# A change to a kernel

A Trainium2 kernel in Tile. Each change is traced through the code before it is run; then its result is given, and at the end why.

## The inputs

From the reference program:

~~~python
D_MODEL = 1024
BATCH = 1
SEQ = 1024
DEPTH = 1
N_META = 16
D_CONV = D_MODEL
CONV_WIDTH = 31
HG_HEADS = 8
HG_DK = 128
HG_DV = D_MODEL // HG_HEADS
D_HK = HG_HEADS * HG_DK
D_HV = HG_HEADS * HG_DV
CHUNK = 64
EPS = 1e-6
SPLIT_SIZES = (D_CONV, D_CONV, D_CONV, D_HK, D_HK, D_HV, D_HV, D_MODEL, D_MODEL)
D_IN = D_CONV * 3 + D_HK * 2 + D_HV * 2 + D_MODEL * 2
_first_inputs = first_inputs
_narrow_inputs = first_inputs
LEFT_CHUNKS = 8
BAND = (LEFT_CHUNKS + 1) * CHUNK
ATT_HEAD_DIM = 64
ATT_HEADS = D_MODEL // 128
ATT_WIDTH = ATT_HEADS * ATT_HEAD_DIM
REL_CLIP = 128
CONV_CH = D_MODEL // 4
CONV_K = 3
SG_WIDTH = D_MODEL // 4
SG_GROUPS = 4
SG_GROUP_DIM = SG_WIDTH // SG_GROUPS
SG_BLOCK = 128
GROUP_DIM = 64
MIX_WIDTH = ATT_WIDTH + CONV_CH + SG_WIDTH
N_GROUPS = MIX_WIDTH // GROUP_DIM
IN_WIDTH = 3 * ATT_WIDTH + 3 * CONV_CH + 2 * SG_WIDTH
D_FF = 4 * D_MODEL
_first_inputs_2 = second_inputs
_narrow_inputs_2 = second_inputs
D_MIX = D_MODEL
OFF_Q = 0
def setup_inputs(seed=0):
    out = dict(first_inputs(seed))
    for name, value in second_inputs(seed + 1).items():
        if name != "x":
            out[name + "_2"] = value
    for name, value in third_inputs(seed + 2).items():
        if name != "x":
            out[name + "_3"] = value
    return out
def setup_inputs(seed=0):
    import zlib
    import numpy as np
    out = dict(_drawn_inputs(seed))
    spreads = {}
    factors = {'rel_bias_2': 2.765}
    for name, (base, spread) in spreads.items():
        noise = np.random.default_rng([zlib.crc32(name.encode()), seed]).standard_normal(out[name].shape)
        drawn = base * np.exp(spread * noise) if base else spread * noise
        out[name] = __import__('jax').numpy.asarray(drawn.astype(out[name].dtype))
    for name, factor in factors.items():
        out[name] = (out[name] * factor).astype(out[name].dtype)
    return out
~~~

## The kernel

This version passes the check below. Parts that the changes do not touch are left out, as marked.

~~~python
from contextlib import ExitStack
import numpy as np
import concourse.bass as bass
from concourse import mybir
F32 = mybir.dt.float32
F32R = mybir.dt.float32r
I32 = mybir.dt.int32
AF = mybir.ActivationFunctionType
ALU = mybir.AluOpType
AX = mybir.AxisListType
PSUM = bass.MemoryType.PSUM
DRAM = bass.MemoryType.DRAM
T = 1024
NM = 16
TM = T + NM
KT = 8
OPS = ("P1", "P2", "P5", "P6", "P7", "P4", "P3")
HALF = 512
XA = NM + HALF
SLOT = 4 * (14 + TM)
WN = 8 * 264
WSPLIT = 4
ALPHA = 2.0 ** 0.25
T2 = ((0, HALF), (HALF, HALF))
NEG = -1e30
VEC_SIZES = (
# ... lines 27 to 31 left out
VECS = {}
NV = 0
# ... lines 34 to 36 left out
class Body:
    def __init__(self, ctx, tc, ins, out):
# ... lines 39 to 41 left out
        self.const = e(tc.tile_pool(name="const", bufs=1))
        self.wp = e(tc.tile_pool(name="wp", bufs=2))
        self.hs = e(tc.tile_pool(name="hs", bufs=8))
        self.dr = e(tc.tile_pool(name="dr", bufs=1, space=DRAM))
        self.psd = e(tc.tile_pool(name="psd", bufs=4, space=PSUM))
        self.pss = e(tc.tile_pool(name="pss", bufs=4, space=PSUM))
        self.wk = e(tc.tile_pool(name="wk", bufs=2))
        nc = self.nc
        c = self.const
        self.vecs = c.tile([128, NV], F32, name="vecs")
        self.ones = c.tile([128, 128], F32, name="ones")
        nc.vector.memset(self.ones, 1.0)
        self.eps6 = c.tile([128, 1], F32, name="eps6")
        nc.vector.memset(self.eps6, 1e-6)
        self.eps5 = c.tile([128, 1], F32, name="eps5")
        nc.vector.memset(self.eps5, 1e-5)
        self.one1 = c.tile([128, 1], F32, name="one1")
        nc.vector.memset(self.one1, 1.0)
    def phase(self, name, bufs=2):
        self.end_phase()
        self.ph = ExitStack()
        self.pw = self.ph.enter_context(self.tc.tile_pool(name="pw" + name, bufs=bufs))
        return self.pw
    def end_phase(self):
        if getattr(self, "ph", None) is not None:
            self.ph.close()
        self.ph = None
    def hp(self):
        return self.tc.high_priority(3000)
    def vec(self, name, j=None, n=1):
        o, k = VECS[name]
        if j is None:
            return self.vecs[:, o:o + k]
        return self.vecs[:, o + j:o + j + n]
    def slot(self, shape, dt=F32, name="slot"):
        return self.hs.tile(shape, dt, tag="slot", name=name)
    def halves(self, name, dt=F32):
        return [self.slot([128, KT, HALF], dt, name=f"{name}{j}") for j in range(2)]
    def wload(self, parts=1):
        ap = self.wq.pop(0)
        n = ap.shape[-1]
        raw = self.wp.tile([128, WN], F32, tag="wraw", name="wraw", bufs=1)[:, :n]
        for o in range(0, n, n // parts):
            self.nc.sync.dma_start(out=raw[:, o:o + n // parts], in_=ap[:, o:o + n // parts])
        return raw, *(self.wp.tile([128, WN], F32R, tag=tag, name=tag)[:, :n] for tag in ("whi", "wlo"))
    def wsplit(self, w, parts=range(WSPLIT)):
        n = w[0].shape[-1] // WSPLIT
        for o in parts:
            self.split(*(a[:, n * o:n * o + n] for a in w))
    def wnext(self, priority=400):
        if not self.wq:
            return
        with self.tc.high_priority(priority):
            w = self.wload()
            self.wsplit(w)
        self.wready.append(w[1:])
    def wget(self, ahead=True):
        if not self.wready:
            self.wnext()
        r = self.wready.pop(0)
        if ahead:
            self.wnext()
        return r
    def split(self, src, hi, lo):
        self.nc.scalar.copy(out=hi, in_=src)
        self.nc.vector.tensor_tensor(out=lo, in0=src, in1=hi.bitcast(F32), op=ALU.subtract)
    def mm3(self, ps, w, x, first, last):
        mm = self.nc.tensor.matmul
        mm(ps, w[0], x[0], start=first, stop=False)
        mm(ps, w[0], x[1], start=False, stop=False)
        mm(ps, w[1], x[0], start=False, stop=last)
    def psum_d(self):
        return self.psd.tile([128, 512], F32, tag="d", name="psd")
    def psum_s(self):
        return self.pss.tile([128, 512], F32, tag="s", name="pss")
    def dense(self, w, f, x, t0=0, n=HALF, kt=KT, ks=None):
        ps = self.psum_d()[:, :n]
        v = [a.rearrange("p (f k c) -> p f k c", k=kt, c=128) for a in w]
        ks = list(ks or range(kt))
        for k in ks:
            y = x(k) if callable(x) else [a[:, k] for a in x]
            self.mm3(ps, [a[:, f, k] for a in v], [a[:, t0:t0 + n] for a in y], k == ks[0], k == ks[-1])
        return ps
    def dense_tok(self, w, x, t0, n=128):
        nf = w[0].shape[-1] // 8
        ps = self.psum_d()[:n, :nf]
        if nf == 256:
            v = [a.rearrange("p (f k c) -> p k f c", k=KT, c=128) for a in w]
        else:
            v = [a.rearrange("p (k c) -> p k c", k=KT) for a in w]
        for k in range(KT):
            self.mm3(ps, [a[:, k, t0:t0 + n] for a in x], [a[:, k] for a in v], k == 0, k == KT - 1)
        return ps
    def colsum(self, src, lhsT=None):
        ps = self.psum_s()[:, :src.shape[-1]]
        self.nc.tensor.matmul(ps, self.ones if lhsT is None else lhsT, src, start=True, stop=True)
        return ps
    def rstd(self, dst, src, scale, eps):
        self.nc.scalar.activation(out=dst, in_=src, func=AF.Sqrt, scale=scale, bias=eps[:dst.shape[0]])
        self.nc.vector.reciprocal(out=dst, in_=dst)
        return dst
    def t(self, tag="t", n=512, dt=F32):
        return self.wk.tile([128, XA], dt, tag=tag, name=tag, bufs=1 if tag == "acc" else 2)[:, :n]
    def p(self, tag, n=TM, **kw):
        return self.pw.tile([128, n], F32, tag=tag, name=tag, **kw)
    def squares(self, c, scale=None, add=None):
        V, S = self.nc.vector, self.nc.scalar
        acc = None
        for k in range(KT):
            x = c(k) if callable(c) else c[:, k]
            sq = self.t("acc" if k == 0 else "t", x.shape[-1])
            kw = {} if scale is None else {"scale": scale[:, k:k + 1]}
            S.activation(out=sq, in_=x, func=AF.Square, **kw)
            if k:
                (add or V).tensor_tensor(out=acc, in0=acc, in1=sq, op=ALU.add)
            else:
                acc = sq
        return acc
    def columns(self, acc):
        n = acc.shape[-1]
        ps = self.psum_s()
        for i, t in enumerate(range(0, n, 128)):
            m = min(128, n - t)
            self.nc.tensor.matmul(ps[:m, i:i + 1], acc[:, t:t + m], self.ones[:, 0:1], start=True, stop=True)
        return ps[:, 0:i + 1]
    def row(self, col, n=None):
        n = n or 128 * col.shape[-1]
        ps = self.psum_s()[:, :n]
        for i, t in enumerate(range(0, n, 128)):
            m = min(128, n - t)
            self.nc.tensor.matmul(ps[:, t:t + m], col[:m, i:i + 1].to_broadcast([m, 128]), self.ident[:m, :m], start=True, stop=True)
        return ps
    def head_wide(self, col):
        wide = self.t("r")
        self.nc.scalar.copy(out=wide.rearrange("p (m c) -> p m c", c=64), in_=col.unsqueeze(2).to_broadcast([128, 8, 64]))
        return wide
    def head_rows(self, wide):
        ps = self.psum_s()
        for m in range(4):
            c = slice(128 * m, 128 * m + 128)
            self.nc.tensor.matmul(ps[:, c], wide[:, c], self.ident, start=True, stop=True)
        return ps
    def col(self):
        return self.wk.tile([128, 4], F32, tag="col", name="col", bufs=8)
    def split_scaled(self, src, scale, hi, lo):
        self.nc.scalar.activation(out=hi, in_=src, func=AF.Copy, scale=scale)
        self.nc.vector.scalar_tensor_tensor(out=lo, in0=src, scalar=scale, in1=hi.bitcast(F32), op0=ALU.mult, op1=ALU.subtract)
    def layernorm_T(self, c, eps, tag="t"):
        V, S = self.nc.vector, self.nc.scalar
        acc = self.t("acc")
        V.tensor_tensor(out=acc, in0=c(0), in1=c(1), op=ALU.add)
        for k in range(2, KT):
            V.tensor_tensor(out=acc, in0=acc, in1=c(k), op=ALU.add)
        mu = self.col()
        S.activation(out=mu, in_=self.columns(acc), func=AF.Copy, scale=1.0 / 1024)
        mu = self.row(mu)
        acc = self.t("acc")
        for k in range(KT):
            V.tensor_tensor(out=c(k), in0=c(k), in1=mu, op=ALU.subtract)
            sq = acc if k == 0 else self.t(tag)
            S.activation(out=sq, in_=c(k), func=AF.Square)
            if k:
                V.tensor_tensor(out=acc, in0=acc, in1=sq, op=ALU.add)
        r = self.row(self.rstd(self.col(), self.columns(acc), 1.0 / 1024, eps))
        for k in range(KT):
            V.tensor_tensor(out=c(k), in0=c(k), in1=r, op=ALU.mult)
    def split_halves(self, src, name, shape=None):
        Y = []
        for hf in range(2):
            y = [self.slot([128, KT, HALF], F32R, name=f"{name}{hf}{j}") for j in range(2)]
            for k in range(KT):
                self.split(src(hf, k), y[0][:, k], y[1][:, k])
            Y.append(y)
        return Y
    def order(self):
        i = self.i
        W = i["w_in"]
# ... lines 219 to 228 left out
        W = i["w_in_2"]
# ... lines 230 to 236 left out
    def run(self):
        nc = self.nc
        self.x0 = [self.slot([128, KT, n], name="xf") for n in (XA, HALF)]
        self.ident = self.const.tile([128, 128], F32, name="ident")
        def load(hf, u):
            n = self.x0[hf].shape[-1] // 2
            for k in range(0, KT, 4):
                t = XA * hf + n * u
                nc.sync.dma_start(out=self.x0[hf][:, k:k + 4, n * u:n * u + n], in_=self.i["xT"][:, k:k + 4, t:t + n])
        with self.hp():
            o = VECS["lb0"][0]
            nc.sync.dma_start(out=self.vecs[:, o:o + 16], in_=self.i["vecs"][:, o:o + 16])
            load(0, 0)
            nc.sync.dma_start(out=self.ident, in_=self.i["ident"])
            self.lb = self.bounds()
            self.wq, self.wready = self.order(), []
            self.w0 = self.wload(2)
            self.wready.append(self.w0[1:])
        load(0, 1)
        for j in (slice(0, o), slice(o + 16, NV)):
            nc.sync.dma_start(out=self.vecs[:, j], in_=self.i["vecs"][:, j])
        load(1, 0)
        load(1, 1)
        H = self.block1()
        self.block3(*self.block2(H))
        self.end_phase()
    def out_proj(self, Y, w_name, ks, res, alpha, post, start=None, each=None):
        V = self.nc.vector
        H, kept = [], {}
        for hf in range(2):
# ... lines 267 to 269 left out
            for p in (2, 3, 1, 0) if hf else range(4):
                w = kept[p] if p in kept else self.wget(hf == 1 or p < 3)
                if hf == 0 and p > 1:
                    kept[p] = w
                for j in range(2):
                    kt = 2 * p + j
                    xr = self.t("xr")
                    with self.hp():
                        self.nc.gpsimd.dma_start(out=xr, in_=res(hf, kt))
                    ps = self.dense(w, j, Y[hf], ks=ks)
                    with self.hp():
                        if alpha is None:
                            V.tensor_tensor(out=h[:, kt], in0=ps, in1=xr, op=ALU.add)
                        else:
                            V.scalar_tensor_tensor(out=h[:, kt], in0=xr, scalar=alpha, in1=ps, op0=ALU.mult, op1=ALU.add)
                    if each is not None:
                        each(hf, kt, h[:, kt])
                if hf == 1 and p == 2:
                    self.wnext()
            if post is not None:
                post(hf, h)
            H.append(h)
        return H
    def mlp_up(self, B, H, up, late=None):
        nc = self.nc
        V, S, PE = nc.vector, nc.scalar, nc.tensor
        self.phase("m", 4)
        hd = self.dr.tile([128, 4, 7, 4, HALF], F32, name="hd")
        def activate(dst, src=None):
            S.activation(out=dst, in_=dst if src is None else src, func=AF.Relu)
            S.activation(out=dst, in_=dst, func=AF.Square)
            return dst
        def store(p, name, src):
            nc.gpsimd.dma_start(out=hd[:, p // 4, OPS.index(name), p % 4], in_=src)
        def sums(p, b11, b12, b21, b22):
            t2, t3, t4 = (self.p("v", HALF) for _ in range(3))
            V.tensor_tensor(out=t3, in0=b22, in1=b12, op=ALU.subtract)
            V.tensor_tensor(out=b12, in0=b12, in1=b11, op=ALU.subtract)
            V.tensor_tensor(out=t2, in0=b22, in1=b12, op=ALU.subtract)
            V.tensor_tensor(out=t4, in0=b21, in1=t2, op=ALU.subtract)
            for name, x in (("P7", t3), ("P5", b12), ("P6", t2), ("P4", t4)):
                store(p, name, x)
        ws = [self.wget(), self.wget(False)]
        hid = {}
        for hf in range(2):
            if hf:
                (b11, b21), (b12, b22) = ([h[:, 4 * kh:4 * kh + 4] for kh in range(2)] for h in H)
                TT = [self.slot([128, 2, 4, HALF], F32R, name=f"T{j}") for j in range(1, 3)]
# ... lines 318 to 333 left out
            for p in range(2):
                for j in range(2):
                    ps = self.dense(ws[p], j, lambda k: [B[hf][k // 4][:, x, k % 4] for x in range(2)])
                    with self.hp():
                        h = hid[j, hf, p] = activate(self.t((("t", "r"), ("xr", "acc"))[hf][j]), ps)
                        if (j, hf) != (0, 1):
                            store(p, {(0, 0): "P1", (1, 0): "P2", (1, 1): "P3"}[j, hf], h)
# ... lines 341 to 345 left out
        NS = 14
        seq = [(n, name) for n in range(NS) for name in OPS]
        st = [{} for _ in range(NS)]
        ring = []
        def load(n):
            if n < NS:
                raw = self.wp.tile([128, WN], F32, tag="wraw", name="wraw", bufs=1)[:, :2048]
                nc.sync.dma_start(out=raw, in_=self.i[up][2 + n])
                st[n]["A"] = {(f + 1, k + 1): raw[:, 1024 * f + 512 * k:1024 * f + 512 * k + 512] for f in range(2) for k in range(2)}
        def prepare(i):
            n, name = seq[i]
            z = st[n]
            if i % 2 == 0:
                tag = ("whi", "wlo")[i // 2 % 2]
                ring.append(self.wp.tile([128, WN], F32R, tag=tag, name=tag)[:, :2048].rearrange("p (o x c) -> p o x c", o=2, x=2))
            op = z[name] = ring[-1][:, i % 2]
            A = z["A"]
            def combine(key, x, y, o, dst=None):
                z[key] = self.p("s", HALF) if dst is None else dst
                V.tensor_tensor(out=z[key], in0=x, in1=y, op=o)
# ... lines 366 to 378 left out
        def product(i):
            n, name = seq[i]
            z = st[n]
            ps = z["ps"] = self.psum_s() if i % 2 else self.psum_d()
            w, x = z[name], moving[name]
            for k in range(4):
                c = slice(128 * k, 128 * k + 128)
                self.mm3(ps, [w[:, y, c] for y in range(2)], [x[:, y, k] for y in range(2)], k == 0, k == 3)
            def add(dst, src, ps=ps):
                V.tensor_tensor(out=dst, in0=ps, in1=src, op=ALU.add)
                return dst
            with self.hp():
                if name == "P1":
                    z["P1s"] = self.t("r")
# ... lines 393 to 398 left out
                elif name == "P6":
                    z["U2"] = add(self.t("xr"), z["P1s"])
                elif name == "P7":
                    z["U3"] = add(self.t("acc"), z["U2"])
                    add(z["U2"], z["U2"], z["P5s"])
                    z["B22"] = activate(add(self.t("r"), z["U3"], z["P5s"]))
# ... lines 405 to 412 left out
        AHEAD = 6
# ... lines 414 to 421 left out
    def mlp_down(self, hd, res, alpha, down, done, tokens=False, step=None):
        nc = self.nc
        V, S = nc.vector, nc.scalar
# ... lines 425 to 428 left out
        def fetch(i):
            name, c = seq[i]
            A[i] = self.slot([128, 2, 4 * HALF], name="A")
            for j, x in enumerate(blocks[name]):
                nc.sync.dma_start(out=A[i][:, j], in_=down[c, x])
        def prepare(i):
            name, c = seq[i]
            raw = [self.p("s" if i % 2 or not i else "v", HALF) for _ in range(4)]
            for k in range(4):
                nc.gpsimd.dma_start(out=raw[k], in_=hd[:, c, OPS.index(name), k])
            x = self.slot([128, 2, 4, HALF], F32R, name="Bx")
            w = [self.wp.tile([128, WN], F32R, tag=tag, name=tag)[:, :4 * HALF] for tag in ("whi", "wlo")]
# ... lines 441 to 447 left out
            for k in range(4):
                u = slice(HALF * k, HALF * k + HALF)
                if a is not None:
                    V.tensor_tensor(out=dst[:, u], in0=a[:, u], in1=b[:, u], op=o)
# ... lines 452 to 454 left out
        def add(dst, x, y):
            V.tensor_tensor(out=dst, in0=x, in1=y, op=ALU.add)
        def residual(dst, src, hf, fh, m):
            i, j = (hf, fh) if tokens else (fh, hf)
            xr = self.t("xr")
            nc.gpsimd.dma_start(out=xr, in_=res[:, 4 * i + m, HALF * j:HALF * j + HALF])
            V.scalar_tensor_tensor(out=dst, in0=xr, scalar=alpha, in1=src, op0=ALU.mult, op1=ALU.add)
        def evacuate(name, m, ps):
            u2, c11, c22, u3 = H
# ... lines 464 to 479 left out
        def product(i):
# ... lines 481 to 486 left out
                    t = self.slot([128, 2, 4, HALF], name=f"sum{j}")
                    H.extend((t[:, 0], t[:, 1]))
            if name == "P4":
                u2, _, c22, u3 = (h[:, c] for h in H)
                add(u2, u2, c22)
                add(c22, c22, u3)
                residual(u3, u3, 0, 1, c)
                residual(c22, c22, 1, 1, c)
                residual(u2, u2, 1, 0, c)
                done(1, 1, c, c22)
            elif name in ("P5", "P3"):
                done(0, int(name == "P3"), c, H[1 if name == "P5" else 3][:, c])
            if step is not None:
                step(name, c)
            for m in range(4):
                ps = banks[name][m]
                for k in range(4):
                    if tokens:
                        a = [x[:, y, k, 128 * m:128 * m + 128] for y in range(2)]
                        b = [y[:, HALF * k:HALF * k + HALF] for y in w]
                    else:
                        a = [y[:, HALF * k + 128 * m:HALF * k + 128 * m + 128] for y in w]
                        b = [x[:, y, k] for y in range(2)]
                    self.mm3(ps, a, b, c == 0 and k == 0, c == 3 and k == 3)
                if c == 3:
                    with self.hp():
                        evacuate(name, m, ps)
        fetch(0)
        fetch(1)
        for i in range(-1, len(seq)):
            if i + 1 < len(seq):
                with self.tc.high_priority(100):
                    prepare(i + 1)
                    if i + 3 < len(seq):
                        fetch(i + 3)
            if i >= 0:
                product(i)
        self.wnext()
        u2, c11, c22, u3 = H
        return [[c11, u3], [u2, c22]]
    def block1(self):
        nc, tc = self.nc, self.tc
        V, S = nc.vector, nc.scalar
        wk = self.phase("1", 4)
        X = []
        for hf, xf in enumerate(self.x0):
            n = xf.shape[-1]
            X.append([self.slot([128, KT, n], F32R, name=f"X{hf}{j}") for j in range(2)])
            for u in (slice(u0, u0 + n // 2) for u0 in range(0, n, n // 2)):
                full, rest = divmod(n // 2, 128)
                acc, r = self.squares(xf[:, :, u]), self.col()
                first = hf == u.start == 0
                if first:
                    self.wsplit(self.w0, (0, 1))
                ps = self.columns(acc)
                self.rstd(r[:, :full], ps[:, :full], 1.0 / 1024, self.eps6)
                if rest:
                    self.rstd(r[:rest, full:full + 1], ps[:rest, full:full + 1], 1.0 / 1024, self.eps6)
                row = self.row(r, n // 2)
                for k in range(KT):
                    V.scalar_tensor_tensor(out=xf[:, k, u], in0=xf[:, k, u], scalar=self.vec("norm_g", k), in1=row,
                                           op0=ALU.mult, op1=ALU.mult)
                    self.split(xf[:, k, u], *(x[:, k, u] for x in X[hf]))
                if first:
                    self.wsplit(self.w0, (2, 3))
        ALL = ((0, 0, 0, 264), (264, 0, 264, 264), (XA, 1, 0, HALF))
        NOM = ((0, 0, NM, HALF), (HALF, 1, 0, HALF))
        lb = self.lb
        od = self.dr.tile([128, KT, T], F32, name="od")
        gates = [self.dr.tile([128, KT, T], F32, name=nm) for nm in ("mconv", "mrec")]
        CA = [self.slot([128, 4, 14 + TM], name=f"CA{j}") for j in range(2)]
        for j in range(2):
            nc.gpsimd.memset(CA[j][:, :, 0:14], 0.0)
        C = lambda hf, k: CA[k // 4][:, k % 4, HALF * hf:HALF * hf + HALF]
        sa = self.slot([128, 2304 + 1152 + 320 + 128], name="hgA")
        sb = self.slot([128, 4 * 1024 + 2], name="hgB")
        v = sa[:, 0:2304].rearrange("p (m c) -> p m c", m=9)
        kT = sa[:, 2304:3456].rearrange("p (m c) -> p m c", m=9)
        masks = sa[:, 3456:3776].bitcast(I32).rearrange("p (l c) -> p l c", l=5)
        nc.sync.dma_start(out=masks, in_=self.i["masks"])
        st = [sb[:, 128 * m:128 * m + 128] for m in range(8)] + [sa[:, 3776:]]
        ob = sb[:, 0:1024]
        attn = sb[:, 1024:2048]
        qs = [sb[:, 2048 + 1025 * j:2048 + 1025 * j + 1025] for j in range(2)]
        nc.gpsimd.memset(attn, 0.0)
        for hp in range(4):
            wf = self.wget(hp > 0)
            fs, ks = [self.p("A"), self.p("A")], []
            for d, hf, t0, n in ALL:
                for j in range(2):
                    S.activation(out=fs[j][:, d:d + n], in_=self.dense(wf, j, X[hf], t0, n), func=AF.Sigmoid)
            for j in range(2):
                h = 2 * hp + j
                f = fs[j]
                V.tensor_scalar(out=f, in0=f, scalar1=lb[:, 3, h:h + 1], scalar2=lb[:, 0, h:h + 1],
                                op0=ALU.mult, op1=ALU.add)
                k = self.p("A")
                V.tensor_scalar(out=k, in0=f, scalar1=-1.0, scalar2=1.0, op0=ALU.mult, op1=ALU.add)
                ks.append(k)
            if hp == 0:
                self.wnext(0)
            wq = self.wget()
            for j in range(2):
                for d, hf, t0, n in NOM:
                    S.activation(out=qs[j][:, 1 + d:1 + d + n], in_=self.dense(wq, j, X[hf], t0, n), func=AF.Silu)
            wi = self.wget()
            for m in range(9):
                hf, t0, n = (0, 0, NM) if m == 8 else (0, NM + 128 * m, 128) if m < 4 else (1, 128 * (m - 4), 128)
                S.copy(out=v[:n, m], in_=self.dense_tok(wi, X[hf], t0, n))
            for j in range(2):
                self.hgrn_head(2 * hp + j, fs[j], ks[j], qs[j], v[:, :, 128 * j:128 * j + 128], attn, masks, kT, st, ob, od)
            wb, wa = self.wget(), self.wget()
            for j in range(2):
                kt = 2 * hp + j
                a = CA[kt // 4][:, kt % 4]
                for d, hf, t0, n in ALL:
                    g = self.t("t", n)
                    ps = self.dense(wb, j, X[hf], t0, n)
                    with self.hp():
                        S.activation(out=g, in_=ps, func=AF.Sigmoid)
                    ps = self.dense(wa, j, X[hf], t0, n)
                    with self.hp():
                        V.tensor_tensor(out=a[:, 14 + d:14 + d + n], in0=ps, in1=g, op=ALU.mult)
                with tc.high_priority(-100000):
                    for t0, n in T2:
                        c = self.t("acc")
                        S.activation(out=c, in_=a[:, t0:t0 + n], func=AF.Identity, scale=self.vec("conv_w", 31 * kt),
                                     bias=self.vec("conv_b", kt))
                        for i in range(1, 31):
                            V.scalar_tensor_tensor(out=c if i < 30 else a[:, t0:t0 + n], in0=a[:, t0 + i:t0 + i + n],
                                                   scalar=self.vec("conv_w", 31 * kt + i), in1=c,
                                                   op0=ALU.mult, op1=ALU.add)
            for dr in gates:
                w = self.wget()
                for j in range(2):
                    for d, hf, t0, n in NOM:
                        g = self.t("t")
                        ps = self.dense(w, j, X[hf], t0, n)
                        with self.hp():
                            S.activation(out=g, in_=ps, func=AF.Sigmoid)
                        nc.gpsimd.dma_start(out=dr[:, 2 * hp + j, d:d + n], in_=g)
        O = self.halves("O")
        for p in range(4):
            w = self.wget()
            for j in range(2):
                kt = 2 * p + j
                for hf, (_, x, t0, n) in enumerate(NOM):
                    o = O[hf][:, kt]
                    nc.gpsimd.dma_start(out=o, in_=od[:, kt, HALF * hf:HALF * hf + HALF])
                    g = self.t("t")
                    ps = self.dense(w, j, X[x], t0, n)
                    with self.hp():
                        S.activation(out=g, in_=ps, func=AF.Silu)
                    V.tensor_tensor(out=o, in0=o, in1=g, op=ALU.mult)
        for hf in range(2):
            self.layernorm_T(lambda k: C(hf, k), self.eps6, "xr")
            for k in range(KT):
                S.activation(out=C(hf, k), in_=C(hf, k), func=AF.Silu, scale=self.vec("ln_g", k), bias=self.vec("ln_b", k))
        zd = self.dr.tile([128, KT, T], F32, name="zd")
        for p in range(4):
            w = self.wget()
            for j in range(2):
                for d, hf, t0, n in NOM:
                    g = self.t("t")
                    ps = self.dense(w, j, X[hf], t0, n)
                    with self.hp():
                        S.activation(out=g, in_=ps, func=AF.Silu)
                    nc.gpsimd.dma_start(out=zd[:, 2 * p + j, d:d + n], in_=g)
        def convolved():
            for hf in range(2):
                for k in range(KT):
                    g = self.t("r")
                    nc.gpsimd.dma_start(out=g, in_=zd[:, k, HALF * hf:HALF * hf + HALF])
                    c = C(hf, k)
                    V.tensor_tensor(out=c, in0=c, in1=g, op=ALU.mult)
        M = None
        for src, gate in ((lambda hf, k: O[hf][:, k], gates[1]), (C, gates[0])):
            Y = self.split_halves(src, "Y")
            first = M is None
            if first:
                M = self.halves("M")
                convolved()
            for p in range(4):
                w = self.wget()
                for j in range(2):
                    kt = 2 * p + j
                    for hf, (t0, n) in enumerate(T2):
                        g = self.t("xr")
                        with self.hp():
                            nc.gpsimd.dma_start(out=g, in_=gate[:, kt, t0:t0 + n])
                        ps = self.dense(w, j, Y[hf])
                        m = M[hf][:, kt]
                        with self.hp():
                            V.tensor_tensor(out=m if first else g, in0=ps, in1=g, op=ALU.mult)
                        if not first:
                            V.tensor_tensor(out=m, in0=m, in1=g, op=ALU.add)
        Y = self.split_halves(lambda hf, k: M[hf][:, k], "Ym")
        self.end_phase()
        gg = self.const.tile([128, 8], F32, name="gg")
        V.tensor_tensor(out=gg, in0=self.vec("final_g"), in1=self.vec("mix_g"), op=ALU.mult)
        self.x2 = self.dr.tile([128, KT, T], F32, name="x2")
        self.N = []
        H = self.out_proj(Y, "w_out", range(KT), lambda hf, kt: self.i["xT"][:, kt, NM + HALF * hf:NM + HALF * hf + HALF], None, None,
                          lambda hf: self.N.append([self.slot([128, KT, HALF], F32R, name=f"N{hf}{j}") for j in range(2)]),
                          lambda hf, kt, h: self.split_scaled(h, gg[:, kt:kt + 1], self.N[hf][0][:, kt], self.N[hf][1][:, kt]))
        self.rc, self.rb = [], []
        for hf, h in enumerate(H):
            r1, r2 = self.col(), self.col()
            self.rstd(r1, self.columns(self.squares(h)), 1.0 / 1024, self.eps6)
            V.tensor_tensor(out=r2, in0=r1, in1=self.columns(self.squares(h, self.vec("final_g"))), op=ALU.mult)
            V.tensor_tensor(out=r2, in0=r1, in1=r2, op=ALU.mult)
            self.rstd(r2, r2, 1.0 / 1024, self.eps6)
            V.tensor_tensor(out=r2, in0=r1, in1=r2, op=ALU.mult)
            self.rc.append(r2)
            rb = self.t("xr")
            S.copy(out=rb, in_=self.row(r2))
            self.rb.append(rb)
            rb = self.row(r1)
            for k in range(KT):
                V.scalar_tensor_tensor(out=h[:, k], in0=h[:, k], scalar=self.vec("final_g", k), in1=rb, op0=ALU.mult, op1=ALU.mult)
                nc.gpsimd.dma_start(out=self.x2[:, k, HALF * hf:HALF * hf + HALF], in_=h[:, k])
    def bounds(self):
        V, S = self.nc.vector, self.nc.scalar
        lb = self.const.tile([128, 4, 8], F32, name="lb")
        V.tensor_tensor(out=lb[:, 0], in0=self.vec("lb0"), in1=self.vec("lb1"), op=ALU.max)
        for j in range(2):
            V.tensor_tensor(out=lb[:, 1 + j], in0=self.vec(f"lb{j}"), in1=lb[:, 0], op=ALU.subtract)
            S.activation(out=lb[:, 1 + j], in_=lb[:, 1 + j], func=AF.Exp)
        V.tensor_tensor(out=lb[:, 2], in0=lb[:, 1], in1=lb[:, 2], op=ALU.add)
        V.reciprocal(out=lb[:, 2], in_=lb[:, 2])
        V.tensor_tensor(out=lb[:, 0], in0=lb[:, 1], in1=lb[:, 2], op=ALU.mult)
        V.tensor_scalar(out=lb[:, 3], in0=lb[:, 0], scalar1=-1.0, scalar2=1.0, op0=ALU.mult, op1=ALU.add)
        return lb
    def hgrn_head(self, h, f, k, q, v, attn, masks, kT, st, ob, od):
        nc = self.nc
        V, S, PE = nc.vector, nc.scalar, nc.tensor
        unit = lambda m: slice(NM + 128 * m, NM + 128 * m + 128)
        G, g0 = f, NM
        for lv in range(7):
            L = 1 << lv
# ... lines 727 to 729 left out
            if L < 32:
                for m in range(8):
                    PE.matmul(ps[:, 64 * m:64 * m + 64], k[:, unit(m)], sel(q)[:, m * 64 // L:(m + 1) * 64 // L],
                              start=True, stop=True)
                V.copy_predicated(out=sel(attn).rearrange("p (m n) l -> p m n l", m=8),
                                  mask=masks[:, lv].rearrange("p (n l) -> p n l", l=L).unsqueeze(1).to_broadcast([128, 8, 64 // L, L]),
                                  data=ps.rearrange("p (m n l) -> p m n l", m=8, l=L))
            else:
                for j in range(64 // L):
                    b = slice(64 * j, 64 * j + L)
                    blocks = lambda a: a.rearrange("p (m n l) -> p m n l", m=8, l=L)[b, :, j]
                    for m in range(8):
                        PE.matmul(blocks(ps)[:, m], k[:, unit(m)][:, b], sel(q)[:, m * (64 // L) + j], start=True, stop=True)
                    S.copy(out=sel(attn).rearrange("p (m n) l -> p m n l", m=8)[b, :, j], in_=blocks(ps))
            g = G[:, g0:g0 + T // L].rearrange("p (n two) -> p n two", two=2)
            V.tensor_tensor(out=sel(q), in0=sel(q), in1=g[:, :, 0:1].to_broadcast([128, n, L]), op=ALU.mult)
# ... lines 746 to 749 left out
            V.tensor_tensor(out=kv, in0=kv, in1=gk[:, :, 1:2].to_broadcast([128, n2, L]), op=ALU.mult)
            G2 = self.t("xr", n2)
            V.tensor_tensor(out=G2, in0=gk[:, :, 0], in1=gk[:, :, 1], op=ALU.mult)
            G, g0 = G2, (NM // (2 * L) if o0 == 0 else 0)
        ps = self.psum_s()
        PE.transpose(ps[:NM, :128], k[:, 0:NM], self.ident)
        S.copy(out=kT[:NM, 8], in_=ps[:NM, :128])
        for b in range(2):
            ps = self.psum_s()
            for i in range(4):
                PE.transpose(ps[:, 128 * i:128 * i + 128], k[:, unit(4 * b + i)], self.ident)
            S.copy(out=kT[:, 4 * b:4 * b + 4], in_=ps)
        ps = self.psum_s()
        PE.matmul(ps[:, :128], kT[:NM, 8], v[:NM, 8], start=True, stop=True)
        S.copy(out=st[0], in_=ps[:, :128])
        for b in range(2):
            ps = self.psum_s()
            for i in range(4):
                m = 4 * b + i
                PE.matmul(ps[:, 128 * i:128 * i + 128], kT[:, m], v[:, m], start=True, stop=True)
            for i in range(4):
                m = 4 * b + i
                V.scalar_tensor_tensor(out=st[m + 1], in0=st[m], scalar=G[:, m:m + 1],
                                       in1=ps[:, 128 * i:128 * i + 128], op0=ALU.mult, op1=ALU.add)
        for b in range(2):
            ps = self.psum_s()
            for i in range(4):
                m = 4 * b + i
                c = slice(128 * m + (i == 0), 128 * m + 128)
                o = ps[:, c.start - 512 * b - 1:c.stop - 512 * b - 1]
                PE.matmul(o, v[:, m], attn[:, c], start=True, stop=False)
                PE.matmul(o, st[m], q[:, c], start=False, stop=True)
            PE.matmul(ps[:, 511:512], st[4 * b + 4], q[:, 512 * b + 512:512 * b + 513], start=True, stop=True)
            o = ob[:, 512 * b:512 * b + 512]
            S.copy(out=o, in_=ps)
            sq = self.t("r")
            S.activation(out=sq, in_=ps, func=AF.Square)
            r = self.rstd(self.t("r"), self.colsum(sq), 1.0 / 128, self.eps6)
            V.scalar_tensor_tensor(out=o, in0=o, scalar=self.vec("gnorm_g", h), in1=r, op0=ALU.mult, op1=ALU.mult)
            nc.gpsimd.dma_start(out=od[:, h, 512 * b:512 * b + 512], in_=o)
    def block2(self, _):
        nc, tc = self.nc, self.tc
        V, S, PE = nc.vector, nc.scalar, nc.tensor
        N = self.N
        wk = self.phase("2", 2)
        rb, rc = self.rb, self.rc
        sgw = self.t("acc").rearrange("p (g t) -> p g t", g=4)
        nc.sync.dma_start(out=sgw, in_=self.i["sg_w"])
        tril = wk.tile([128, 128], F32, name="tril", bufs=1)
        nc.sync.dma_start(out=tril, in_=self.i["tri"])
        V.tensor_tensor(out=sgw, in0=sgw, in1=tril.unsqueeze(1).to_broadcast([128, 4, 128]), op=ALU.mult)
        vt = self.slot([128, 8, 512], name="vt")
        ws = [self.wget(), self.wget()]
        for hf in range(2):
            for p in range(2):
                for m in range(4 * hf, 4 * hf + 4):
                    ps = self.dense_tok(ws[p], N[hf], 128 * (m % 4))
                    with self.hp():
                        S.copy(out=vt[:, m, 256 * p:256 * p + 256], in_=ps)
        for m in range(8):
            S.activation(out=vt[:, m], in_=vt[:, m], func=AF.Copy, scale=rc[m // 4][:, m % 4:m % 4 + 1])
        blk = wk.tile([128, 2], F32, name="blk", bufs=1)
        V.memset(blk, 0.0)
# ... lines 813 to 816 left out
        def project(i):
            w = self.wget()
            for hf in range(2):
                for j in range(2):
                    ps = self.dense(w, j, N[hf])
                    hi, lo = (qk[i % 2][:, j, x, HALF * hf:HALF * hf + HALF] for x in range(2))
                    a = self.t("t")
                    V.scalar_tensor_tensor(out=a, in0=ps, scalar=0.125 if j == 0 else 1.0, in1=rb[hf], op0=ALU.mult, op1=ALU.mult)
                    self.split(a, hi, lo)
                    yield
        def scores(i, e, m, bias, ss):
            nk = min(m + 1, 5)
            c0, b0, n = 128 * (m + 1 - nk), 128 * (5 - nk), 128 * nk
            rows = slice(64 * e, 64 * e + 64)
            ql = [qk[i % 2][rows, 0, x, 128 * m:128 * m + 128] for x in range(2)]
            s = self.p("sc", 640)
            st = self.p("st", 3, bufs=4)
            step = n if n <= 512 else n // 2
            for o in range(0, n, step):
# ... lines 836 to 838 left out
                with self.tc.high_priority(500):
                    V.tensor_tensor_reduce(out=s[:, o:o + step], in0=ps[:, :step], in1=bias[:, b0 + o:b0 + o + step], scale=1.0,
                                           scalar=st[:, 1:2] if o else NEG, op0=ALU.add, op1=ALU.max,
                                           accum_out=st[:, 0:1] if o + step == n else st[:, 1:2])
# ... lines 843 to 922 left out
        bs = wk.tile([128, 8, 6], F32, name="bs", bufs=1)
        mv = wk.tile([128, 8, 2], F32, name="mv", bufs=1)
# ... lines 925 to 938 left out
        gr = wk.tile([128, 8, 4], F32, name="gr", bufs=1)
# ... lines 940 to 974 left out
        Z = []
        for hf in range(2):
# ... lines 977 to 1007 left out
        res = self.dr.tile([128, KT, T], F32, name="res")
        B = []
        def post(hf, h):
            r = self.row(self.rstd(self.col(), self.columns(self.squares(h)), 1.0 / 1024, self.eps6))
            B.append([self.slot([128, 2, 4, HALF], F32R, name=f"B{hf}{j}") for j in range(2)])
            for k in range(KT):
                V.scalar_tensor_tensor(out=h[:, k], in0=h[:, k], scalar=self.vec("mlp_g", k), in1=r, op0=ALU.mult, op1=ALU.mult)
                b = B[hf][k // 4]
                self.split(h[:, k], b[:, 0, k % 4], b[:, 1, k % 4])
        Hn = self.out_proj(Z, "w_out_2", (0, 1, 2, 3, 6, 7, 4, 5), lambda hf, kt: self.x2[:, kt, HALF * hf:HALF * hf + HALF], None, post,
                          each=lambda hf, kt, h: nc.gpsimd.dma_start(out=res[:, kt, HALF * hf:HALF * hf + HALF], in_=h))
        self.x3 = self.dr.tile([128, KT, T], F32, name="x3")
        g = self.vec("fin2_g")
        squares, tiles = {}, []
        def operand(hf, kt, h):
            if len(self.N) == hf:
                self.N.append([self.slot([128, KT, HALF], F32R, name=f"N{hf}{j}") for j in range(2)])
            self.split_scaled(h, g[:, kt:kt + 1], self.N[hf][0][:, kt], self.N[hf][1][:, kt])
        def done(hf, fh, m, h):
            first = hf not in squares
            if first:
                squares[hf] = self.t("r" if hf else "acc")
            sq = squares[hf] if first else self.t("t")
            S.activation(out=sq, in_=h, func=AF.Square)
            if not first:
                V.tensor_tensor(out=squares[hf], in0=squares[hf], in1=sq, op=ALU.add)
            if (hf, fh) == (1, 0):
                operand(hf, m, h)
            else:
                tiles.append((hf, 4 * fh + m, h))
        def step(name, c):
            if name == "P3" and c > 1:
                for x in [x for x in tiles if c == 3 or x[0] == 0]:
                    operand(*x)
                    tiles.remove(x)
        H = self.mlp_down(self.mlp_up(B, Hn, "w_up_2"), res, 1.0, self.i["w_down_2"], done, step=step)
        self.rc, self.rb = [], []
        def scale(hf):
            r = self.rstd(self.col(), self.columns(squares[hf]), 1.0 / 1024, self.eps6)
            rb = self.t("r")
            S.copy(out=rb, in_=self.row(r))
            self.rc.append(r)
            self.rb.append(rb)
        def store(hf):
            for k in range(KT):
                h = H[hf][k // 4][:, k % 4]
                V.scalar_tensor_tensor(out=h, in0=h, scalar=g[:, k:k + 1], in1=self.rb[hf], op0=ALU.mult, op1=ALU.mult)
            for k in range(0, KT, 4):
                nc.gpsimd.dma_start(out=self.x3[:, k:k + 4, HALF * hf:HALF * hf + HALF], in_=H[hf][k // 4])
        return scale, store
    def block3(self, scale, store):
        nc, tc = self.nc, self.tc
        V, S, PE = nc.vector, nc.scalar, nc.tensor
        X, rb, rc = self.N, self.rb, self.rc
        wk = self.phase("3", 2)
        one = lambda name, shape: wk.tile(shape, F32, name=name, bufs=1)
# ... lines 1064 to 1069 left out
        for hf in range(2):
# ... lines 1071 to 1084 left out
        for hf in range(2):
# ... lines 1086 to 1092 left out
        V.tensor_scalar(out=c3(lf), in0=gt[:, :, 4:8], scalar1=-1.0, scalar2=None, op0=ALU.mult)
        V.tensor_tensor(out=c3(l2), in0=gt[:, :, 4:8], in1=c3(lf), op=ALU.min)
        S.activation(out=l2, in_=l2, func=AF.Exp)
        S.activation(out=l2, in_=l2, func=AF.Ln, bias=self.one1)
        V.tensor_scalar_min(out=c3(lf), in0=gt[:, :, 4:8], scalar1=0.0)
        V.tensor_tensor(out=lf, in0=lf, in1=l2, op=ALU.subtract)
# ... lines 1099 to 1101 left out
        S.copy(out=a, in_=ps[:, :32])
        V.tensor_tensor(out=c3(b), in0=gt[:, :, 0:4], in1=c3(a), op=ALU.subtract)
# ... lines 1104 to 1107 left out
        S.copy(out=rows, in_=ps[:32, 0:256].rearrange("p (j t) -> p j t", j=2))
        cm = one("cm", [32, 128])
        V.tensor_tensor_scan(out=cm, data0=rows[:, 0], data1=rows[:, 0], initial=-3.0e38, op0=ALU.max, op1=ALU.max)
# ... lines 1111 to 1114 left out
        S.copy(out=r1[:, 0:2], in_=ps[:1, 0:64].rearrange("p (j t) -> p j t", j=2))
        V.tensor_tensor(out=r1[:, 1], in0=r1[:, 0], in1=r1[:, 1], op=ALU.add)
# ... lines 1117 to 1120 left out
        V.tensor_copy(out=r1[:, 3, 4:32], in_=r1[:, 2, 0:28])
        V.tensor_tensor(out=r1[:, 4], in0=r1[:, 0], in1=r1[:, 3], op=ALU.add)
        V.tensor_tensor(out=r1[:, 4], in0=r1[:, 4], in1=r1[:, 2], op=ALU.subtract)
        S.activation(out=r1[:, 4], in_=r1[:, 4], func=AF.Exp)
        V.tensor_tensor(out=r1[:, 5], in0=r1[:, 0], in1=r1[:, 2], op=ALU.subtract)
# ... lines 1126 to 1128 left out
        S.copy(out=bc, in_=ps[:, :96].rearrange("p (j t) -> p j t", j=3))
# ... lines 1130 to 1132 left out
        V.tensor_tensor(out=mx, in0=ps[:, 0:32], in1=bc[:, 0], op=ALU.max)
        V.tensor_tensor(out=si, in0=bc[:, 0], in1=mx, op=ALU.subtract)
        S.activation(out=si, in_=si, func=AF.Exp)
        V.tensor_tensor(out=em, in0=a, in1=mx, op=ALU.add)
        S.activation(out=em, in_=em, func=AF.Exp, scale=-1.0)
        V.tensor_tensor(out=we, in0=b, in1=bc[:, 2], op=ALU.add)
        S.activation(out=we, in_=we, func=AF.Exp)
        ps = self.psum_s()
        PE.transpose(ps[:32, 0:128], mx, self.ident)
        R = one("R", [32, 128])
        S.activation(out=R, in_=ps[:32, 0:128], func=AF.Copy, scale=-1.0)
# ... lines 1144 to 1263 left out
        Z = []
        for hf in range(2):
# ... lines 1266 to 1270 left out
        B = []
        res = self.dr.tile([128, 8, 1024], F32, name="res")
        def post(hf, h):
            self.layernorm_T(lambda k: h[:, k], self.eps5)
            B.append([self.slot([128, 2, 4, HALF], F32R, name=f"B{hf}{j}") for j in range(2)])
            for k in range(KT):
                S.activation(out=h[:, k], in_=h[:, k], func=AF.Identity, scale=self.vec("ln1_g", k), bias=self.vec("ln1_b", k))
                b = B[hf][k // 4]
                self.split(h[:, k], b[:, 0, k % 4], b[:, 1, k % 4])
        H = self.out_proj(Z, "w_out_3", (4, 5, 6, 7, 0, 1, 2, 3), lambda hf, kt: self.x3[:, kt, HALF * hf:HALF * hf + HALF], ALPHA, post)
        def turn(hf):
            for m in range(4):
                for fh in range(2):
                    ps = self.psum_s()
                    for k in range(4):
                        PE.transpose(ps[:, 128 * k:128 * k + 128], H[hf][:, 4 * fh + k, 128 * m:128 * m + 128], self.ident)
                    t = self.t("acc" if m % 3 == 2 else "xr")
                    (V.tensor_copy if hf and fh else S.copy)(out=t, in_=ps)
                    nc.gpsimd.dma_start(out=res[:, 4 * hf + m, HALF * fh:HALF * fh + HALF], in_=t)
        turn(0)
        hd = self.mlp_up(B, H, "w_ff1_3", lambda: turn(1))
        gb = self.wp.tile([128, WN], F32, tag="wraw", name="ln2", bufs=1)[:, :2048].rearrange("p (j c) -> p j c", j=2)
        nc.sync.dma_start(out=gb, in_=self.i["ln2"])
        bs, mv = self.p("bs", 8 * 12, bufs=1).rearrange("p (c h s) -> p c h s", c=8, h=2), self.p("mv", 8 * 3, bufs=1).rearrange("p (c s) -> p c s", c=8)
        tiles = {}
# ... lines 1296 to 1315 left out
def pairs(w, nf=2):
    k, n = w.shape
    kt = 16 // nf
    return np.ascontiguousarray(
        w.reshape(k // (128 * kt), kt, 128, n // (128 * nf), nf, 128).transpose(0, 3, 2, 4, 1, 5).reshape(-1, 128, 2048))
def cols(v):
    return v.reshape(-1, 128).T
def layout(d):
# ... lines 1324 to 1369 left out
    for lv in range(5):
        L = 1 << lv
# ... lines 1372 to 1377 left out
def kernel(**inputs):
# ... lines 1379 to 1383 left out
    aps = {n[3:-5]: nc.dram_tensor(n, v.shape, mybir.dt.from_np(v.dtype), kind="ExternalInput").ap() for n, v in arrays.items()}
    out = nc.dram_tensor("out_0_dram", (128, 8, 1024), F32, kind="ExternalOutput").ap()
# ... lines 1386 to 1392 left out
~~~

## The check

Each version is built for the chip and then run in the instruction-level simulator with its race detector on. The run must end, and the outputs must be finite and agree with the reference within bounds. A version can fail by a data race, a semaphore race, a deadlock, NaN or inf, wrong values, a read of memory that it has not written, or a refusal by the build. The simulator fills memory that was never written with NaN and refuses most reads of bytes that still belong to an earlier tile. Tile gives a tile its slot at its first write; tiles of one tag take their slots in the order in which the code first writes them, while other ready work may be reordered; a deadlock over slots is found when the kernel is built.

## Change 1, to the kernel above

~~~diff
--- before.py
+++ after.py
@@ -144,16 +144,16 @@
         return self.wk.tile([128, XA], dt, tag=tag, name=tag, bufs=1 if tag == "acc" else 2)[:, :n]
     def p(self, tag, n=TM, **kw):
         return self.pw.tile([128, n], F32, tag=tag, name=tag, **kw)
-    def squares(self, c, scale=None, add=None):
+    def squares(self, c, scale=None, tag="acc"):
         V, S = self.nc.vector, self.nc.scalar
         acc = None
         for k in range(KT):
             x = c(k) if callable(c) else c[:, k]
-            sq = self.t("acc" if k == 0 else "t", x.shape[-1])
+            sq = self.t(tag if k == 0 else "t", x.shape[-1])
             kw = {} if scale is None else {"scale": scale[:, k:k + 1]}
             S.activation(out=sq, in_=x, func=AF.Square, **kw)
             if k:
-                (add or V).tensor_tensor(out=acc, in0=acc, in1=sq, op=ALU.add)
+                V.tensor_tensor(out=acc, in0=acc, in1=sq, op=ALU.add)
             else:
                 acc = sq
         return acc
@@ -529,13 +529,14 @@
         V, S = nc.vector, nc.scalar
         wk = self.phase("1", 4)
         X = []
-        for hf, xf in enumerate(self.x0):
+        def normed(hf):
+            xf = self.x0[hf]
             n = xf.shape[-1]
             X.append([self.slot([128, KT, n], F32R, name=f"X{hf}{j}") for j in range(2)])
-            for u in (slice(u0, u0 + n // 2) for u0 in range(0, n, n // 2)):
+            for i, u in enumerate(slice(u0, u0 + n // 2) for u0 in range(0, n, n // 2)):
                 full, rest = divmod(n // 2, 128)
-                acc, r = self.squares(xf[:, :, u]), self.col()
-                first = hf == u.start == 0
+                acc, r = self.squares(xf[:, :, u], tag=("r", "xr")[i]), self.col()
+                first = hf == i == 0
                 if first:
                     self.wsplit(self.w0, (0, 1))
                 ps = self.columns(acc)
@@ -570,11 +571,34 @@
         qs = [sb[:, 2048 + 1025 * j:2048 + 1025 * j + 1025] for j in range(2)]
         nc.gpsimd.memset(attn, 0.0)
         for hp in range(4):
-            wf = self.wget(hp > 0)
             fs, ks = [self.p("A"), self.p("A")], []
-            for d, hf, t0, n in ALL:
+            def forget(x):
+                for d, hf, t0, n in ALL:
+                    for j in range(2):
+                        if hf == x:
+                            S.activation(out=fs[j][:, d:d + n], in_=self.dense(wf, j, X[hf], t0, n), func=AF.Sigmoid)
+            def query(x):
+                d, hf, t0, n = NOM[x]
                 for j in range(2):
-                    S.activation(out=fs[j][:, d:d + n], in_=self.dense(wf, j, X[hf], t0, n), func=AF.Sigmoid)
+                    S.activation(out=qs[j][:, 1 + d:1 + d + n], in_=self.dense(wq, j, X[hf], t0, n), func=AF.Silu)
+            if hp == 0:
+                wf = self.wget(False)
+                normed(0)
+                self.wnext(0)
+                forget(0)
+                wq = self.wget(False)
+                query(0)
+                normed(1)
+                forget(1)
+                self.wnext()
+                query(1)
+            else:
+                wf = self.wget()
+                forget(0)
+                forget(1)
+                wq = self.wget()
+                query(0)
+                query(1)
             for j in range(2):
                 h = 2 * hp + j
                 f = fs[j]
@@ -583,12 +607,6 @@
                 k = self.p("A")
                 V.tensor_scalar(out=k, in0=f, scalar1=-1.0, scalar2=1.0, op0=ALU.mult, op1=ALU.add)
                 ks.append(k)
-            if hp == 0:
-                self.wnext(0)
-            wq = self.wget()
-            for j in range(2):
-                for d, hf, t0, n in NOM:
-                    S.activation(out=qs[j][:, 1 + d:1 + d + n], in_=self.dense(wq, j, X[hf], t0, n), func=AF.Silu)
             wi = self.wget()
             for m in range(9):
                 hf, t0, n = (0, 0, NM) if m == 8 else (0, NM + 128 * m, 128) if m < 4 else (1, 128 * (m - 4), 128)
~~~

### Trace

1. Hunks in order.
 - `squares`: the parameter `add` becomes `tag`; the first square takes `self.t(tag if k == 0 else "t", ...)` from the `wk` pool; the sum is always on VectorE.
 - `block1` head: the loop over `self.x0` becomes `def normed(hf)`, writing `X` tiles (tag "slot") and using `wk` tags "r"/"xr", "t", "col" and PSUM tag "s".
 - Head loop: `forget(x)` and `query(x)` are defined; for `hp == 0`, `normed(0)` and `normed(1)` run inside the loop. Weight tags "whi", "wlo", "wraw" are touched, along with `fs`, `qs`.
 - The old `wnext(0)`, `wq` and Silu lines are removed.

2. `squares` accumulator. "r" and "xr" take `bufs=2` (only "acc" gets 1), each tile `[128, XA]`, that is 528 columns. Half 0 needs 264 columns, half 1 needs 256. Does anything recycle the accumulator too soon? In `normed` each is read by `self.columns(acc)` and then dropped. Two calls make two "r" and two "xr" tiles, so both tags fit in two buffers. The add with in0 and out the same tile is a plain VectorE operation in SBUF. Printed callers never pass `add`; unprinted callers cannot be checked. This closes.

3. Names in the closures. `forget` reads `wf` and `query` reads `wq`, both locals of `block1`, evaluated at the call. In the `hp == 0` branch `wf = self.wget(False)` precedes `forget(0)`, and `wq = self.wget(False)` precedes `query(0)`. `X[0]` is appended by `normed(0)` before `forget(0)`, `X[1]` by `normed(1)` before `forget(1)`. No unset name remains.

4. Indices of `forget` and `query`. `ALL` is (0,0,0,264), (264,0,264,264), (528,1,0,512). `forget(0)` writes `fs[j]` columns 0 to 527 and `forget(1)` columns 528 to 1039, which together are TM = 1040. `query(0)` uses `NOM[0]` = (0,0,16,512), writing columns 1 to 512 of `qs[j]`; `query(1)` writes 513 to 1024. The same cells as before are covered.

5. Weights for `hp == 0`. `run` appended `self.w0[1:]` to `wready`. `wget(False)` pops it without a prefetch. Who writes its hi and lo? `normed(0)` does: `wsplit(self.w0, (0, 1))` and later `(2, 3)`, both before `forget(0)`. Next `wnext(0)` loads "wraw" (one buffer) after w0's raw reads, and fills the second "whi"/"wlo" buffer. `wget(False)` pops that as `wq`. `self.wnext()` after `forget(1)` needs a third "whi"; its two buffers hold `wf` and `wq`, and `wf`'s last reader, `forget(1)`, is already emitted. Then `wi = self.wget()` pops that one and prefetches a fourth, which waits for `wq`, finished at `query(1)`. No cycle arises here. The contents of `order` are left out, but the number of pops is unchanged.

6. Phase tag "A". `fs` takes two and `ks` two per trip, pool `pw1` with `bufs=4`. `fs` is first written by `forget`, `k` later. Four buffers suffice for trip 0, and later trips reuse finished ones.

7. Tag "slot". `self.hs` has `bufs=8`, and every `self.slot` call uses tag "slot". A tile takes its slot at its first write. Did moving `normed` alter that order? In the code before the change the first writes went:
 - `x0[0]`, `x0[1]` (loads in `run`): 2 slots
 - X00, X01, X10, X11 (`split`): 6 slots
 - CA0, CA1 (`nc.gpsimd.memset(CA[j][:, :, 0:14], 0.0)`): 8 slots
 - `sa` (masks DMA), `sb` (`nc.gpsimd.memset(attn, 0.0)`): these take the slots of `x0[0]` and `x0[1]`, whose last reads are in the finished normalisation.
 Ten tiles passed through eight slots because both `x0` tiles were dead before the ninth and tenth were written.

8. The order after the change. `normed` is only defined at its old place. The lines after it (`CA` with its memsets, `sa` with `nc.sync.dma_start(out=masks, ...)`, `sb` with the `attn` memset) run first, before `for hp in range(4)`. So the first writes go:
 - `x0[0]`, `x0[1]`: slots 1, 2
 - CA0, CA1: 3, 4
 - `sa`: 5
 - `sb`: 6
 - X00, X01 from `normed(0)`, at `self.split(xf[:, k, u], *(x[:, k, u] for x in X[hf]))` with k = 0: 7, 8
 All eight are taken. `normed(0)` runs on to its last trip, i = 1, k = 7, which is the last access to `x0[0]`; slot 1 is then free.

9. `normed(1)`. The first half reads `x0[1]` columns 0 to 255: squares, columns, rstd, row, then for k = 0 the scaling of `xf[:, 0, u]` in place. `split` then writes X10 with `self.nc.scalar.copy(out=hi, in_=src)`. X10 is the ninth tile and takes slot 1. The next instruction, `tensor_tensor(out=lo, in0=src, in1=hi.bitcast(F32), op=ALU.subtract)`, is the first write of X11, the tenth tile.

10. Is any slot free for X11? Holder by holder:
 - CA0, CA1: written by the gated convolution input in each head pair and read by `C` until late in `block1`; live.
 - `sa`: holds `v`, `kT`, masks and a state, used by `hgrn_head` in all trips; live.
 - `sb`: `attn`, `qs`, `ob`, states; live. `query(0)` has already written `qs`.
 - X00, X01: read by later `dense` calls on `X[0]`, among them the second weight for `wi` and the gates; live.
 - X10: just begun, read by `forget(1)`; live.
 - `x0[1]`: its `src` is read by this very subtract, then by k = 1 to 7 and by the second half, i = 1; live.
 X11 can therefore only take `x0[1]`'s slot, and `x0[1]` is released only after instructions that include every write to X11.

11. Can reordering or another release break this? Tiles of one tag are first written in code order, so X11 cannot pass ahead of `sa` or `sb`. The later readers of CA, `sa` and `sb` lie behind `forget(1)` in their data: the hgrn heads need `fs` columns 528 to 1039, which come from X10 and X11. Each possible release thus depends, directly or through X11, on the write that is waiting. The cycle closes on every schedule, and nothing in the omitted lines lies between these writes in `block1`, which is printed throughout here.

12. Weighing. Steps 2 to 6 show no fault. Steps 8 to 11 show the tenth "slot" tile waiting for `x0[1]`, which waits for that tile's own writes; this is certain and is met while slots are being allocated, before any value can be wrong. The forecast is a deadlock over slots, found when the kernel is built.

Verdict before the run: it deadlocks (chance of passing: 3 in 100).

### Result

The version deadlocked.

~~~text
DeadlockException: Deadlock detected!
Tile wraw_664 (needed by I-665, InstDMACopy from kernel.py::85) is waiting for a slot of tag 'wraw' (without tag= or offset=, a tile's tag is its name) of pool 'wp' (bufs=1); all of that tag's slots are held by wraw_594.
Tile whi_596 (needed by I-598, InstTensorCopy from kernel.py::106) is waiting for a slot of tag 'whi' (without tag= or offset=, a tile's tag is its name) of pool 'wp' (bufs=2); all of that tag's slots are held by whi_104, whi_262.
Tile X11_429 (needed by I-464, InstTensorTensor from kernel.py::107) is waiting for a slot of tag 'slot' of pool 'hs' (bufs=8); all of that tag's slots are held by CA0_120, CA1_121, X00_130, X01_131, X10_428, hgA_124, hgB_125, xf_85.
If the tiles on a line above must be live at the same time, raise bufs= for their tag or give some of them another tag.
  line 1404, in kernel: with _tile.TileContext(nc) as tc:
~~~

## Trying a fix

Steps 8 to 10 found this fault. X11_429 is the tenth "slot" tile, refused at I-464 while hgA_124 and the seven other holders, xf_85 among them, stay live. The waits of whi_596 and wraw_664 follow, since whi_104 is read by forget(1), which needs X11.

~~~diff
--- before.py
+++ after.py
@@ -565,5 +565,4 @@
         kT = sa[:, 2304:3456].rearrange("p (m c) -> p m c", m=9)
         masks = sa[:, 3456:3776].bitcast(I32).rearrange("p (l c) -> p l c", l=5)
-        nc.sync.dma_start(out=masks, in_=self.i["masks"])
         st = [sb[:, 128 * m:128 * m + 128] for m in range(8)] + [sa[:, 3776:]]
         ob = sb[:, 0:1024]
@@ -590,4 +589,5 @@
                 query(0)
                 normed(1)
+                nc.sync.dma_start(out=masks, in_=self.i["masks"])
                 forget(1)
                 self.wnext()
~~~

First writes now run x0[0], x0[1], CA0, CA1, hgB, X00, X01, X10: eight slots. X11 takes the slot of x0[0], which normed(0) has finished, and hgA takes that of x0[1] after normed(1). The masks, v and kT are first used later, in the heads. The masks load waits on the sync queue, but nothing that frees x0[1] needs a later load there. A hidden second fault elsewhere remains possible, though the weight waits should dissolve. Chance of passing: 88 in 100.

The patched version passed the check.

The pass confirms that moving the first write of hgA behind `normed(1)` ends the slot deadlock, and that the `whi` and `wraw` waits were consequences; it does not time anything, and the patched version was not run on a chip. The patch cures the fault. It keeps the whole change; the masks load now waits for the last use of `x0[1]`. hgB can stay where it was.

## Why change 1 failed

The check's rule and `bufs=8` decide the case: a tile takes its slot at its first write, in code order within the tag, so a first write that finds all eight slots held waits for a release, and the build deadlocks when every possible release depends on the write that waits. Before the change, both `xf` tiles had finished their normalisation when `sa` and `sb` were first written, and that protected these lines.

On a chip. The build stops while the instructions are being ordered, so no program exists and nothing reaches a chip.

The trace in hindsight. Steps 8 to 10 decided it, and the run bears them out.

Step 11 is false in one reason: "The later readers of CA, `sa` and `sb` lie behind `forget(1)` in their data: the hgrn heads need `fs`". CA is not passed to `hgrn_head`. Its half-1 columns come from `self.dense(wb, j, X[hf], t0, n)` and the `wa` product, which need X11 directly and need weights whose `whi` slot waits for `forget(1)`. The conclusion of that step stands. Step 10 also slips in calling `wi` the second weight: it is the third, after `wf` and `wq`, and it is used through `dense_tok`; X00 and X01 are live all the same.

Step 5 found no cycle in the weights themselves. The patched version agrees, since it passed with the order of the weights unchanged. No deciding step rested on left-out lines.

To carry over. When a change delays the first and last uses of some tiles of a shared tag, list the first writes of that tag in their new order against `bufs`. Wherever all slots are held, check that at least one holder can be released by work that does not depend, directly or through other tiles, on the waiting write.
